# A change to a kernel

A Trainium2 kernel in raw Bass. Each change is traced through the code before it is run; then its result is given, and at the end why.

## The inputs

From the reference program:

~~~python
D_MODEL = 2048
BATCH = 1
SEQ = 256
DEPTH = 1
MIX_WIDTH = D_MODEL
DIFF_WIDTH = MIX_WIDTH // 2
MLA_WIDTH = MIX_WIDTH - DIFF_WIDTH
DIFF_HEAD_DIM = 64
DIFF_V_DIM = 2 * DIFF_HEAD_DIM
DIFF_HEADS = DIFF_WIDTH // DIFF_V_DIM
DIFF_ROT_DIM = DIFF_HEAD_DIM // 4
ROPE_THETA = 500000.0
LAMBDA_INIT_STD = 0.1
MLA_V_DIM = 128
MLA_HEADS = MLA_WIDTH // MLA_V_DIM
MLA_NOPE_DIM = 128
MLA_ROPE_DIM = 64
MLA_ROPE_THETA = 10000.0
Q_LORA_RANK = D_MODEL // 4
KV_LORA_RANK = D_MODEL // 8
D_FF = 4 * D_MODEL
Q_BLOCK = 128
NORM_EPS = 1e-6
N_MOD = 6
DIFF_Q_COLS = DIFF_HEADS * 2 * DIFF_HEAD_DIM
DIFF_K_COLS = DIFF_HEADS * 2 * DIFF_HEAD_DIM
DIFF_V_COLS = DIFF_HEADS * DIFF_V_DIM
IN_COLS = DIFF_Q_COLS + DIFF_K_COLS + DIFF_V_COLS + Q_LORA_RANK + KV_LORA_RANK + MLA_ROPE_DIM
FOX_HEADS = 8
FOX_HEAD_DIM = 128
FOX_WIDTH = FOX_HEADS * FOX_HEAD_DIM
NSA_HEADS = 8
NSA_KV_GROUPS = 2
NSA_HPG = NSA_HEADS // NSA_KV_GROUPS
NSA_QK_DIM = 192
NSA_V_DIM = 128
CMP_BLOCK = 32
def setup_inputs(seed=0):
    out = dict(first_inputs(seed))
    for name, value in second_inputs(seed + 1).items():
        if name != "x":
            out[name + "_2"] = value
    return out
def setup_inputs(seed=0):
    import zlib
    import numpy as np
    out = dict(_drawn_inputs(seed))
    spreads = {}
    factors = {'g_norm_mix': 8.0,
     'lambda_q1': 200.0,
     'lambda_k1': 64.0,
     'lambda_q2': 8.0,
     'lambda_k2': 8.0,
     'g_diff_sub': 6.597,
     'g_q_a': 8.0,
     'g_kv_a': 8.0,
     'g_norm_ffn': 3.283,
     'norm_attn_2': 5.527,
     'fox_f_bias_2': 64.0,
     'fox_q_gain_2': 8.0,
     'fox_k_gain_2': 8.0,
     'nsa_q_gain_2': 8.0,
     'nsa_kc_gain_2': 8.0,
     'nsa_ks_gain_2': 8.0,
     'nsa_kw_gain_2': 8.0,
     'cmp_pe_k_2': 8.0,
     'cmp_pe_v_2': 42.794,
     'norm_ffn_2': 4.033}
    for name, (base, spread) in spreads.items():
        noise = np.random.default_rng([zlib.crc32(name.encode()), seed]).standard_normal(out[name].shape)
        drawn = base * np.exp(spread * noise) if base else spread * noise
        out[name] = __import__('jax').numpy.asarray(drawn.astype(out[name].dtype))
    for name, factor in factors.items():
        out[name] = (out[name] * factor).astype(out[name].dtype)
    return out
~~~

## The kernel

This version passes the check below. Parts that the changes do not touch are left out, as marked.

~~~python
from contextlib import ExitStack
import numpy as np
import concourse.bass as bass
from concourse import mybir
F32 = mybir.dt.float32
F32R = mybir.dt.float32r
I32 = mybir.dt.int32
U8 = mybir.dt.uint8
ACT = mybir.ActivationFunctionType
ALU = mybir.AluOpType
AX = mybir.AxisListType.X
P = 128
D = 2048
KD = D // P
T = 256
NT = T // P
CW = 512
# ... lines 18 to 20 left out
HEADS = 8
DIFF_W = 1024
Q_LORA, KV_LORA, ROPE_M, ROPE_D = 512, 256, 64, 16
IN1 = 3 * DIFF_W + Q_LORA + KV_LORA + ROPE_M
# ... lines 25 to 30 left out
HALF1 = FF1 // 2
FOX_W = 1024
# ... lines 33 to 37 left out
GB0 = GA0 + D
GROUPS, HPG = 2, 4
CMP, STRIDE, NB, HID = 32, 16, 15, 256
ROWS = GROUPS * NB
FOX_SCALE = 128.0 ** -0.5
# ... lines 43 to 48 stand in the diff
PI_IN = 3.1415925
class At:
    def __init__(self, k, m=0, i=0):
        self.k, self.m, self.i = k, m, i
    def __add__(self, d):
        return At(self.k + d, self.m, self.i)
    def times(self, f, base=0):
        return At(self.k * f + base, self.m * f, self.i)
    def slot(self, ring):
        assert self.m % ring == 0
        return self.k % ring
    def round(self, ring):
        return At(self.k // ring, self.m // ring, self.i)
    def val(self, d=0):
        return self.i * self.m + (self.k + d) if self.m else self.k + d
    def known(self):
        return self.m == 0
# ... lines 66 to 89 left out
def build(nc, A, out):
    ctx = ExitStack()
    with ctx:
        sems = {}
        def S(name):
            if name not in sems:
                sems[name] = ctx.enter_context(nc.semaphore(name))
            return sems[name]
        def sb(name, shape, dt=F32):
            return ctx.enter_context(nc.sbuf_tensor(name, shape, dt))
        ident = sb("ident", [P, P])
        upper = sb("upper", [P, P])
        ones = sb("ones", [P, P])
        vecA = sb("vecA", [P, P])
        vecB = sb("vecB", [P, 72])
        modT = sb("modT", [P, 96])
# ... lines 106 to 123 left out
        h_hi = sb("h_hi", [P, KD, T], F32R)
        h_lo = sb("h_lo", [P, KD, T], F32R)
        used = []
        def place(name, shape, dt, kib):
            size = int(np.prod(shape[1:])) * 4
            with ExitStack() as s:
                if kib:
                    s.enter_context(nc.sbuf_tensor(name + "_under", [P, int(kib * 1024)], U8))
# ... lines 132 to 138 stand in the diff
        pos_i = place("pos_i", [P, NT], I32, 17)
        pos_f = place("pos_f", [P, NT], F32, 17.125)
# ... lines 141 to 149 left out
        proj = place("proj", [P, NT, IN1], F32, 28)
# ... lines 151 to 153 left out
        dqT = place("dqT", [P, HEADS, T], F32, 59)
        dkT = place("dkT", [P, HEADS, T], F32, 67)
        o_tok = place("o_tok", [P, NT, DIFF_W], F32, 28)
        osq = place("osq", [P, NT, DIFF_W], F32, 75)
# ... lines 158 to 173 stand in the diff
        gtmp = [place(f"gtmp{b}", [P, CW], F32, 68 + 2 * b) for b in range(2)]
        gfin = [place(f"gfin{c}", [P, CW], F32, kib) for c, kib in enumerate((64, 66, 72, 82))]
# ... lines 176 to 222 left out
        acc = [ctx.enter_context(nc.psum_tensor(f"acc{b}", [P, NT, CW], F32)) for b in range(2)]
        tp = [ctx.enter_context(nc.psum_tensor(f"tp{b}", [P, CW], F32)) for b in range(2)]
# ... lines 225 to 242 left out
        for nk in ([KD] * 8 + [4] * 3 + [2] * 4 + [KD] * 4 + ([KD] * 8 + [32] * 4) * 2 + [KD] * 7 + [KD] * 7
                   + [KD] * 3 + [KD, 8, KD, 8] * 4 + [KD] * 4
                   + [KD] * (2 * GRP2[0]) + [4 * GRP2[0]] * 4 + [KD] * (2 * GRP2[1]) + [4 * GRP2[1]] * 4):
# ... lines 246 to 263 left out
        tp_full = [S(f"tp_full{b}") for b in range(2)]
        tp_free = [S(f"tp_free{b}") for b in range(2)]
# ... lines 266 to 278 left out
        def load_chunk(ring, w, row0, col, width, nk, h, L, between=None):
# ... lines 280 to 303 left out
        def act_halves(act, nk, width, h, L, after=None, macs=0):
# ... lines 305 to 310 left out
        def dve_halves(dve, nk, width, h, L, after=None, macs=0, mac=None):
            nh = -(-nk // 2)
# ... lines 313 to 320 left out
        def pe_halves(pe, nk, width, h, a, st_hi, st_lo, before=None, after=None):
# ... lines 322 to 338 left out
        def pe_transposes(pe, use, blocks):
            b, r = use.slot(2), use.round(2)
            if not r.known() or r.k:
                pe.wait_ge(tp_free[b], r.val())
# ... lines 343 to 345 left out
            last.then_inc(tp_full[b], 1)
        def uses_before(upto, b):
            return (upto + 1 - b) // 2
        def tp_wait(eng, use):
            eng.wait_ge(tp_full[use.slot(2)], use.round(2).val(1))
            return tp[use.slot(2)], tp_free[use.slot(2)]
        block = ctx.enter_context(nc.Block())
        @block.sync
        def _(sp):
            n = Counts()
            ring = Ring(sp)
# ... lines 357 to 363 stand in the diff
                nonlocal macs_so_far
# ... lines 365 to 368 left out
            def weights(w, chunks, nk, row0=0, col0=0, uniform=None, widths={}, macs=0):
                nonlocal macs_so_far
                nh, nl = -(-nk // 2), -(-nk // 4) + macs
                where = mac_after(nk, macs)
                def chunk(c):
                    def between(q, L):
                        if q in where:
                            ada(c.times(macs, macs_so_far) + where.index(q), L)
                            return True
                    load_chunk(ring, w, row0, c.times(CW, col0).val(), widths.get(c.k, CW) if c.known() else CW, nk,
                               c.times(nh, n.half), c.times(nl, n.load), between)
                chunk_loop(sp, chunks, chunks if uniform is None else uniform, chunk,
                           lambda i: ring.enter(i, {lo_done.name: 2 * nh, mac_done.name: 2 * macs}), ring.leave)
# ... lines 382 to 396 stand in the diff
            assert macs_so_far == 6 * KD
            w2 = A["w_in_2"][0]
            weights(w2, 7, KD, uniform=6, widths={6: HEADS})
            weights(w2, 7, KD, col0=NSA0, uniform=6, widths={6: NSA_W - 6 * CW})
            w1k = A["cmp_w1_k_2"][0].rearrange("(l d) h -> d l h", d=QH)
            w1v = A["cmp_w1_v_2"][0].rearrange("(l d) h -> d l h", d=P)
# ... lines 403 to 443 left out
        def _(pool):
# ... lines 445 to 463 left out
            for lo, width, base in ((0, P, 0), (P, T, P)):
                for tile, fill in ((dist, NEG), (cmask, -NEG)):
                    last = nc.gpsimd.affine_select(out=tile[:, lo:lo + width], in_=tile[:, lo:lo + width],
                                                   pattern=[[-1, width]], compare_op=ALU.is_ge, fill=fill, base=base,
# ... lines 468 to 473 stand in the diff
            link(nc.gpsimd.memset(maskc[:], 1.0))
# ... lines 475 to 478 left out
            pool.sem_inc(S("cmp_masks"), 1)
        @block.scalar
        def _(act):
            n = Counts()
            link = Chain(act, S("act_order"))
            act.dma_start(rowsA[0:96, :], A["b_ada"][0].rearrange("(r c) -> r c", c=P)).then_inc(S("rowsA_loaded"), 16)
            act.dma_start(rowsA[96:112, :], A["c"][0].rearrange("(r c) -> r c", c=P)).then_inc(S("rowsA_loaded"), 16)
            act.dma_start(rowsA[112:128, :], A["g_norm_mix"][0].rearrange("(r c) -> r c", c=P)).then_inc(
# ... lines 487 to 489 left out
            for t, vec in enumerate(("lambda_q1", "lambda_k1", "lambda_q2", "lambda_k2")):
                act.dma_start(lams[:, t, :], A[vec].partition_broadcast(P).rearrange("p a b -> p (a b)")).then_inc(
# ... lines 492 to 531 left out
            def scaled(tag, chunks):
                for c in chunks:
                    cols = slice(c * CW, (c + 1) * CW)
# ... lines 535 to 572 left out
            def weights(chunks, nk, drain, uniform=None, widths={}, first=None, late=None, macs=0, leave_last=False,
                        during={}):
                nh, nl = -(-nk // 2), -(-nk // 4) + macs
                def chunk(c):
                    def after(j):
                        if c.known() and c.k == 0:
                            if first:
                                first(j)
                        elif j == min(1, nh - 1):
                            drain(c + -1)
                        elif j == 3 and late:
                            late(c + -1)
                        if c.known() and c.k in during:
                            during[c.k](j)
                    act_halves(act, nk, widths.get(c.k, CW) if c.known() else CW, c.times(nh, n.half),
                               c.times(nl, n.load), after, macs)
                chunk_loop(act, chunks, chunks if uniform is None else uniform, chunk)
                if not leave_last:
                    drain(At(chunks - 1))
                    if late:
                        late(At(chunks - 1))
                n.half += nh * chunks
                n.load += nl * chunks
                n.acc += chunks
            def copy_out(dst, nk, widths={}, rstd=None):
                nh, half0, acc0 = -(-nk // 2), n.half, n.acc
# ... lines 599 to 626 left out
            nc.scalar.activation(lsq[:], proj[:, :, LAT0:LAT0 + Q_LORA + KV_LORA], ACT.Square).then_inc(
# ... lines 628 to 630 left out
            for p in range(3):
                bank, free = tp_wait(act, At(use + p))
                if p >= 2:
                    act.wait_ge(S("lat_ready"), p - 1)
                for kk in range(2):
                    k = 2 * p + kk
                    g = gain("g_q_a", k) if k < 4 else gain("g_kv_a", k - 4)
                    last = nc.scalar.activation(pd[1][:, p % 2, kk, :], bank[:, kk * T:(kk + 1) * T], ACT.Copy, scale=g)
                last.then_inc(free, 1)
            use += 3
            for u in range(8):
                if (use + u) % 2 == 0:
                    bank, free = tp_wait(act, At(use + u))
                    dst, scale = (dqT, DIFF_SCALE) if u < 4 else (dkT, 1.0)
                    nc.scalar.activation(dst[:, 2 * (u % 4):2 * (u % 4) + 2, :].rearrange("p a b -> p (a b)"),
                                         bank[:], ACT.Copy, scale=scale).then_inc(free, 1)
            use += 8 + 1
            for i in range(HEADS + 1):
                if i < HEADS:
                    act.wait_ge(S("diff_max"), i + 1)
                    for c in range(2):
                        for t in range(NT):
# ... lines 653 to 656 left out
                if i >= 1:
                    h = i - 1
                    bank, free = tp_wait(act, At(use + h))
                    if h >= 2:
                        act.wait_ge(S("diff_pv"), h - 1)
                    nc.scalar.activation(pdT[h % 2][:].rearrange("p a b -> p (a b)"), bank[:], ACT.Copy).then_inc(free, 1)
# ... lines 663 to 673 left out
            for u in range(4):
                bank, free = tp_wait(act, At(use + u))
# ... lines 676 to 680 left out
            for u in range(12):
                if (use + u) % 2 == 0:
                    bank, free = tp_wait(act, At(use + u))
                    g = u // 4
                    dst, parts, scale = ((qnT, P, MLA_SCALE), (qrT, 64, MLA_SCALE), (knT, P, 1.0))[g]
                    nc.scalar.activation(dst[0:parts, 2 * (u % 4):2 * (u % 4) + 2, :].rearrange("p a b -> p (a b)"),
# ... lines 687 to 692 stand in the diff
                    for t in range(NT):
                        k = 2 * i + t
# ... lines 695 to 700 stand in the diff
                    if h >= 2:
                        act.wait_ge(S("mla_pv"), h - 1)
                    nc.scalar.activation(pmT[h % 2][:].rearrange("p a b -> p (a b)"), bank[:], ACT.Copy).then_inc(free, 1)
# ... lines 704 to 718 stand in the diff
                if 1 <= j < 5:
                    o1_piece(j + 3)
            def squares_of_x1(c):
# ... lines 722 to 728 stand in the diff
                if not (c.known() and c.k == 0):
                    tp_wait(act, c.times(2, ff_use - 1))
                a = c + ff_acc
                nc.scalar.activation(relu[:], acc[a.slot(2)][:], ACT.Relu).then_inc(acc_free[a.slot(2)], 2)
            def f_hi_out(c):
                for b in range(2):
                    bank, _ = tp_wait(act, c.times(2, ff_use + b))
                    nc.scalar.activation(f_hi[:, bass.ds(c.times(4).val(2 * b), 2), :],
                                         bank[:].rearrange("p (a b) -> p a b", a=2), ACT.Copy).then_inc(
                                             S("f_hi_done"), 1)
            for part in range(2):
                ff_use, ff_half, ff_acc = use + 8 * (part == 0), n.half, n.acc
                weights(8, KD, relu_drain, late=f_hi_out, macs=0 if part else 2, leave_last=True, first=first_chunk(
# ... lines 742 to 748 stand in the diff
                    elif j == 3:
                        f_hi_out(At(7))
                    elif j == 4 and part == 1:
# ... lines 752 to 759 stand in the diff
                def mix2_squares(c):
# ... lines 761 to 763 left out
                def during_next(c):
# ... lines 765 to 770 left out
                            mix2_piece(2 * c + (j - 10) // 2)
# ... lines 772 to 777 stand in the diff
                elif j == 3:
# ... lines 779 to 791 left out
            def fox_turned(u):
                bank, free = tp_wait(act, At(fox_use + u))
# ... lines 794 to 796 left out
            def square_part(j):
                if 2 <= j < 6:
# ... lines 799 to 801 left out
                    t, cols = j % 2, slice((j - 2) // 2 * FOX_W, ((j - 2) // 2 + 1) * FOX_W)
# ... lines 803 to 1060 left out
        def _(dve):
# ... lines 1062 to 1066 left out
            def scaled(tag, chunks):
                for c in chunks:
                    cols = slice(c * CW, (c + 1) * CW)
                    V.tensor_scalar(xs[:, 1, cols], x[:, 1, cols], stat[:, 7:8], None, ALU.mult).then_inc(
                        S(tag + "_xs1"), 1)
            def norm(tag):
                dve.wait_ge(S(tag + "_sumsq"), 4)
                token_sums(stat[:, 0:2], 0)
                V.tensor_scalar(stat[:, 2:4], stat[:, 0:2], 1.0 / D, EPS, ALU.mult, ALU.add).then_inc(S(tag + "_var"), 1)
                dve.wait_ge(S(tag + "_std"), 1)
                link(V.reciprocal(stat[:, 6:8], stat[:, 4:6]))
                dve.sem_inc(S(tag + "_rstd"), 1)
                scaled(tag, range(2))
            bank, free = tp_wait(dve, At(0))
            V.tensor_copy(vecA[:], bank[:, 0:P]).then_inc(free, 1)
            dve.wait_ge(free, 1)
            dve.sem_inc(S("vec_made"), 1)
            dve.wait_ge(S("c_sigmoid"), 1)
# ... lines 1085 to 1096 stand in the diff
                    V.scalar_tensor_tensor(a[:], w, c_k, a[:], ALU.mult, ALU.add).then_inc(S("mac_done"), 1)
            def one_mac():
                nonlocal macs_so_far
# ... lines 1100 to 1105 left out
            def mod_column(g, use):
                bank, free = tp_wait(dve, At(use))
                link(V.tensor_tensor(modT[:, g * KD:(g + 1) * KD], bank[:, 0:KD], vecA[:, g * KD:(g + 1) * KD], ALU.add))
                dve.sem_inc(free, 1)
            def norm_scale(k, m, g):
                link(V.scalar_tensor_tensor(gmod[:, k * KD:(k + 1) * KD], modT[:, m:m + KD], 1.0, g, ALU.add, ALU.mult))
                dve.sem_inc(S("mod_made"), 1)
# ... lines 1113 to 1183 left out
            def weights(chunks, nk, drain, uniform=None, widths={}, first=None, late=None, macs=0, leave_last=False,
                        during={}):
                nonlocal macs_so_far
                nh, nl = -(-nk // 2), -(-nk // 4) + macs
                def chunk(c):
                    def after(j):
                        if c.known() and c.k == 0:
                            if first:
                                first(j)
                        elif j == min(1, nh - 1):
                            drain(c + -1)
                        elif j == 3 and late:
                            late(c + -1)
                        if c.known() and c.k in during:
                            during[c.k](j)
                    dve_halves(dve, nk, widths.get(c.k, CW) if c.known() else CW, c.times(nh, n.half),
                               c.times(nl, n.load), after, macs, lambda o, L: mac(c.times(macs, macs_so_far) + o, L))
                chunk_loop(dve, chunks, chunks if uniform is None else uniform, chunk)
                if not leave_last:
                    drain(At(chunks - 1))
                    if late:
                        late(At(chunks - 1))
                n.half += nh * chunks
                n.load += nl * chunks
                n.acc += chunks
                macs_so_far += macs * chunks
            def copy_out(dst, nk, widths={}, rstd=None):
                nh, half0, acc0 = -(-nk // 2), n.half, n.acc
# ... lines 1212 to 1247 left out
            def rope_early(j):
# ... lines 1249 to 1252 left out
                if j in (3, 5):
                    lo = 0 if j == 3 else DIFF_W
                    rope(proj[:, :, lo:lo + DIFF_W].rearrange("p t (h d) -> p t h d", d=64), ROPE_D // 2, cosd, sind, 16, rt)
            w7 = {7: IN1 - 7 * CW}
            use = 4
            weights(8, KD, copy_out(proj, KD, w7), uniform=6, widths=w7, macs=2, during={6: rope_early},
# ... lines 1259 to 1265 stand in the diff
                link(V.tensor_reduce(stat[:, 2 * k:2 * k + 2], lsq[:, :, lo:lo + width], AX, ALU.add))
                link(V.tensor_scalar(stat[:, 2 * k:2 * k + 2], stat[:, 2 * k:2 * k + 2], 1.0 / width, EPS,
                                     ALU.mult, ALU.add))
            dve.sem_inc(S("lat_var"), 1)
            kr = proj[:, :, IN1 - ROPE_M:IN1].rearrange("p t (h d) -> p t h d", h=1)
# ... lines 1271 to 1277 left out
            dve.sem_inc(S("lat_normed"), 1)
            for p in range(3):
                u = At(use + p)
                dve.wait_ge(tp_free[u.slot(2)], u.round(2).val(1))
                split_sbuf(pd[1][:, p % 2], c_hi[:, 2 * p:2 * p + 2, :], c_lo[:, 2 * p:2 * p + 2, :], S("lat_ready"))
            use += 3
            for u in range(8):
                if (use + u) % 2 == 1:
                    bank, free = tp_wait(dve, At(use + u))
                    dst, scale = (dqT, DIFF_SCALE) if u < 4 else (dkT, 1.0)
                    V.tensor_scalar(dst[:, 2 * (u % 4):2 * (u % 4) + 2, :].rearrange("p a b -> p (a b)"),
                                    bank[:], scale, None, ALU.mult).then_inc(free, 1)
            use += 8
            bank, free = tp_wait(dve, At(use))
            V.tensor_copy(krT[:], bank[0:64, 0:T]).then_inc(free, 1)
            use += 1
            for i in range(HEADS + 2):
                if 1 <= i <= HEADS:
                    h = i - 1
                    dve.wait_ge(S("diff_exp"), i)
# ... lines 1298 to 1327 left out
            def o_variance(j):
                link(V.tensor_scalar(rcp[:, 0:16], rcp[:, 0:16], 1.0 / P, EPS, ALU.mult, ALU.add))
                dve.sem_inc(S("o_var"), 1)
# ... lines 1331 to 1336 left out
                                ALU.mult).then_inc(S("o_normed"), 1)
# ... lines 1338 to 1345 stand in the diff
            for u in range(12):
                if (use + u) % 2 == 1:
                    bank, free = tp_wait(dve, At(use + u))
                    dst, parts, scale = ((qnT, P, MLA_SCALE), (qrT, 64, MLA_SCALE), (knT, P, 1.0))[u // 4]
# ... lines 1350 to 1352 left out
            o1_piece = split_piece(oT, h_hi, h_lo, "o1")
            for i in range(HEADS + 2):
# ... lines 1355 to 1370 left out
                if i >= 2:
# ... lines 1372 to 1388 stand in the diff
                        gate_there(use)
                    dve.wait_ge(half_used, c.times(nh, half0).val(nh))
# ... lines 1391 to 1397 stand in the diff
                        last = V.tensor_tensor(x[:, t, cols], x[:, t, cols], gtmp[t][:], ALU.add)
                    last.then_inc(ready, 1)
                return drain
# ... lines 1401 to 1410 stand in the diff
            ffc = 0
            def square_drain(c):
                a = c + ff_acc
                dve.wait_ge(acc_free[a.slot(2)], a.round(2).times(2).val(2))
                V.tensor_tensor(relu[:], relu[:], relu[:], ALU.mult).then_inc(S("relu_squared"), 1)
            def f_lo_out(c):
                r = c + ffc
                for b in range(2):
                    dve.wait_ge(S("f_hi_done"), r.times(2).val(b + 1))
                    cols, u = bass.ds(c.times(4).val(2 * b), 2), c.times(2, ff_use + b)
                    V.tensor_tensor(f_lo[:, cols, :], tp[u.slot(2)][:].rearrange("p (a b) -> p a b", a=2),
                                    f_hi[:, cols, :].bitcast(F32), ALU.subtract).then_inc(tp_free[u.slot(2)], 1)
            for part in range(2):
                ff_use, ff_acc = use + 8 * (part == 0), n.acc
                during_ff1 = (first_chunk(lambda: norm("ff"), modulated("ff", use), lambda: scaled("ff", range(2, 4))) if part == 0 else
                              lambda j: x_drain(At(3)) if j == 1 else None)
                weights(8, KD, square_drain, late=f_lo_out, macs=0 if part else 2, leave_last=True, first=during_ff1)
                use = ff_use + 16
                def during_ff2(j):
                    if j == 1:
# ... lines 1431 to 1443 stand in the diff
                    cols = slice(c * CW, (c + 1) * CW)
                    for t in range(NT):
                        last = V.tensor_tensor(x[:, t, cols], x[:, t, cols], gfin[c][:], ALU.mult)
# ... lines 1447 to 1455 left out
                weights(4, HALF1 // P, x_drain, first=during_ff2, leave_last=True, uniform=0,
# ... lines 1457 to 1485 left out
            def finish_x3(j):
                if 2 <= j < 6:
                    t, cols = j % 2, slice((j - 2) // 2 * (D // 2), ((j - 2) // 2 + 1) * (D // 2))
# ... lines 1489 to 1497 left out
            def head_sums(j):
                if 4 <= j < 8:
                    dve.wait_ge(S("fox_squares"), j - 3)
                    t, part = j % 2, (j - 4) // 2
# ... lines 1502 to 1504 left out
            def during_v(j):
# ... lines 1506 to 1511 left out
                if 2 <= j < 6:
                    t, part = j % 2, (j - 2) // 2
# ... lines 1514 to 1814 left out
            for g, size in enumerate(GRP2):
# ... lines 1816 to 1864 left out
                x_drain = add_to_x(4 * size, S("y_ready") if last_group else None)
# ... lines 1866 to 1868 left out
        def _(pe):
            n = Counts()
            MM, TR = nc.tensor.matmul, pe_transposes
# ... lines 1872 to 1877 left out
            def ada_sum(g, use):
                a, u = acc_ada[g], At(use)
                b = u.slot(2)
                pe.wait_ge(tp_free[b], u.round(2).val())
                pe.wait_ge(S("mac_done"), (g + 1) * KD)
                for k in range(KD):
                    last = MM(tp[b][:, k:k + 1], a[:, k * P:(k + 1) * P], ones[:, 0:1], start=True, stop=True)
                last.then_inc(tp_full[b], 1)
# ... lines 1886 to 1904 left out
            def prepared(tag):
                return (lambda j: pe.wait_ge(S(tag + "_ready"), j + 1)), None
# ... lines 1907 to 1918 left out
            def weights(chunks, nk, st_hi, st_lo, uniform=None, widths={}, first=(None, None), late=None, during={}):
                nh = -(-nk // 2)
                def chunk(c):
                    is_first = c.known() and c.k == 0
                    def after(j):
                        if is_first:
                            if first[1]:
                                first[1](j)
                        elif j == 1 and late:
                            late(c + -1)
                        if c.known() and c.k in during:
                            during[c.k](j)
                    before = first[0] if is_first else None
                    pe_halves(pe, nk, widths.get(c.k, CW) if c.known() else CW, c.times(nh, n.half), c + n.acc,
                              st_hi, st_lo, before, after)
                chunk_loop(pe, chunks, chunks if uniform is None else uniform, chunk)
                n.half += nh * chunks
                n.acc += chunks
# ... lines 1937 to 1942 left out
            for p in range(3):
                TR(pe, At(use + p), grid(proj, LAT0 + 2 * p * P))
            use += 3
            for u in range(8):
                TR(pe, At(use + u), grid(proj, 2 * u * P))
            use += 8
            TR(pe, At(use), [((slice(0, 64), slice(t * P, (t + 1) * P)), proj[:, t, IN1 - ROPE_M:IN1]) for t in range(NT)])
            use += 1
            for b in range(2):
                pe.wait_ge(tp_free[b], uses_before(use, b))
            for i in range(HEADS + 2):
                if i < HEADS:
# ... lines 1955 to 1966 left out
                if i >= 2:
                    h = i - 2
                    u = At(use + h)
                    pe.wait_ge(tp_free[u.slot(2)], u.round(2).val(1))
# ... lines 1971 to 1980 left out
            pe.wait_ge(S("o_normed"), NT)
# ... lines 1982 to 1989 stand in the diff
                step = (QH, QH, T)[u // 4]
                return [((slice(0, width), slice(kk * T + t * P, kk * T + (t + 1) * P)),
                         src[:, t, (2 * (u % 4) + kk) * step + base:(2 * (u % 4) + kk) * step + base + width])
                        for kk in range(2) for t in range(NT)]
            for u in range(12):
                TR(pe, At(use + u), head_pair(u))
# ... lines 1996 to 2001 stand in the diff
                        pe.wait_ge(S("mla_exp"), i - 1)
                    for t in range(NT):
                        dst = acc[i % 2][:, 0, t * T:(t + 1) * T]
# ... lines 2005 to 2010 stand in the diff
                    TR(pe, At(use + h), grid(pm[h % 2], 0))
                if i >= 2:
                    h = i - 2
                    u = At(use + h)
                    pe.wait_ge(tp_free[u.slot(2)], u.round(2).val(1))
                    if h >= 2:
                        pe.wait_ge(S("mla_o"), h - 1)
                    for kk in range(2):
                        last = MM(sc[h % 2][:, 0:T], kv_tok[:, kk, h * T + P:(h + 1) * T], pmT[h % 2][:, kk, :],
# ... lines 2020 to 2040 stand in the diff
            def turn_relu(c):
                r = c + ffc
                pe.wait_ge(S("relu_squared"), r.val(1))
                for b in range(2):
                    TR(pe, c.times(2, ff_use + b), grid(relu, 2 * b * P))
            def wait_hidden(upto):
                for b in range(2):
                    pe.wait_ge(tp_free[b], uses_before(upto, b))
            for part in range(2):
                ff_use = use + 8 if part == 0 else use
                weights(8, KD, h_hi, h_lo, late=turn_relu, first=modulated("ff", use) if part == 0 else (None, None))
                use = ff_use + 16
                all_split = use
                def before(j):
                    if j in (0, HALF1 // P // 2 - 2):
                        wait_hidden(all_split - (2 if j == 0 else 0))
# ... lines 2057 to 2068 stand in the diff
                weights(4, HALF1 // P, f_hi, f_lo, uniform=0, first=(before, during_ff2),
                        during={c + 1: turn_gained(c) for c in range(3)} if part else {})
# ... lines 2071 to 2308 left out
~~~

## The check

Each version is built for the chip and then run in the instruction-level simulator with its race detector on. The run must end, and the outputs must be finite and agree with the reference within bounds. A version can fail by a data race, a semaphore race, a deadlock, NaN or inf, wrong values, a read of memory that it has not written, or a refusal by the build. The simulator fills memory that was never written with NaN and refuses most reads of bytes that still belong to an earlier tile. The race detector takes semaphore waits and drains, with what follows from them, as order. Queue order serves between TensorE's matmuls and transposes, except in the row-tile case below; on another engine it does not order a compute instruction's write after an earlier compute instruction's read, whatever the distance. It also counts as data races, when nothing orders them, two engines on one PSUM bank and 32-partition quadrant, reads included; two matmuls from different row tiles of one tiling mode into one bank and quadrant; and two Pool instructions in which different Q7 cores both read or both write the same 16 partitions, the cores being counted from each operand's start partition. A wait on an engine's compute instruction covers its earlier compute instructions. Most reads of SBUF or PSUM bytes last written under another tensor's name are refused, padding included.

## Change 1, to the kernel above

~~~diff
--- before.py
+++ after.py
@@ -43,6 +43,8 @@
 NSA_SCALE = 192.0 ** -0.5
 SLOPES = [float(2.0 ** (-8.0 * (h + 1) / HEADS)) for h in range(HEADS)]
 GRP2 = (6, 5)
+ADA_ORDER = (0, 1, 3, 2, 4, 5)
+GATE_M, GATE_F = 3, 5
 CAUSAL = P + T
 ROUND = 12582912.0
 PI2 = (6.28125, float(np.float32(0.0019350051879882812)), float(np.float32(2 * np.pi - 6.28125 - 0.0019350051879882812)))
@@ -132,7 +134,7 @@
                 t = s.enter_context(nc.sbuf_tensor(name, shape, dt))
             used.append((kib + size / 1024, name))
             return t
-        acc_ada = [place(f"acc_ada{g}", [P, D], F32, kib) for g, kib in enumerate((0, 8, 0, 8, 44, 75))]
+        acc_ada = [place(f"acc_ada{g}", [P, D], F32, kib) for g, kib in enumerate((0, 8, 0, 8, 44, 74))]
         lams = place("lams", [P, 4, 64], F32, 40)
         rowsA = place("rowsA", [P, P], F32, 16)
         rowsB = place("rowsB", [96, P], F32, 16.5)
@@ -158,16 +160,15 @@
         pd = [place(f"pd{b}", [P, 2, NT, T], F32, 75 + 4 * b) for b in range(2)]
         pdT = [place(f"pdT{b}", [P, 2, T], F32, (40, 55.25)[b]) for b in range(2)]
         q_tok = place("q_tok", [P, NT, 1536], F32, 44)
-        kv_tok = place("kv_tok", [P, NT, D], F32, 59)
+        kv_tok = place("kv_tok", [P, NT, D], F32, 60)
         qnT = place("qnT", [P, HEADS, T], F32, 28)
         knT = place("knT", [P, HEADS, T], F32, 36)
-        qrT = place("qrT", [64, HEADS, T], F32, 75)
-        krT = place("krT", [64, T], F32, 83)
+        qrT = place("qrT", [64, HEADS, T], F32, 76)
+        krT = place("krT", [64, T], F32, 58.5)
         pm = [place(f"pm{b}", [P, NT, T], F32, 16 + 2 * b) for b in range(2)]
         pmT = [place(f"pmT{b}", [P, 2, T], F32, 20 + 2 * b) for b in range(2)]
-        rt2 = place("rt2", [P, 4, NT * 8 * 32], F32, 75)
-        gate_b = place("gate_b", [P, D], F32, 74)
-        dgt = place("dgt", [P, 4, P], F32, 72)
+        rt2 = place("rt2", [P, 4, NT * 8 * 32], F32, 76)
+        gate_m = place("gate_m", [P, D], F32, 52)
         f_hi = place("f_hi", [P, HALF1 // P, T], F32R, 0)
         f_lo = place("f_lo", [P, HALF1 // P, T], F32R, 32)
         relu = place("relu", [P, NT, CW], F32, 64)
@@ -357,7 +358,7 @@
             mac_done = S("mac_done")
             macs_so_far = 0
             def ada(m, L):
-                group, k = m.k // KD, At(m.k % KD, m.m, m.i)
+                group, k = ADA_ORDER[m.k // KD], At(m.k % KD, m.m, m.i)
                 src = A["w_ada"][0][bass.ds(k.times(P).val(), P), group * D:(group + 1) * D]
                 ring(L, raw[:, L.slot(RING)].rearrange("p a b -> p (a b)"), src, mac_done, m + 1)
             def ada_loads(count):
@@ -382,15 +383,23 @@
                 n.half += nh * chunks
                 n.load += nl * chunks
                 macs_so_far += macs * chunks
+            def gate_bias(position, nth):
+                group = ADA_ORDER[position]
+                sp.wait_ge(S("gate_zero"), nth)
+                sp.dma_start(acc_ada[position][0:1, :],
+                             A["b_ada"][0][group * D:(group + 1) * D].rearrange("(r c) -> r c", r=1)).then_inc(
+                                 S("gate_bias"), 16)
             ada_loads(RING)
             sp.dma_start(x[:], A["x"][0].rearrange("(t p) d -> p t d", p=P)).then_inc(S("x_loaded"), 16)
             ada_loads(2 * KD - RING)
             weights(A["w_in"][0], 8, KD, uniform=6, widths={7: IN1 - 7 * CW}, macs=2)
+            gate_bias(GATE_M, 1)
             ada_loads(HEADS + 1)
             weights(A["w_q_b"][0], 3, 4, uniform=0, macs=1)
             weights(A["w_kv_b"][0], 4, 2, uniform=0, macs=1)
             ada_loads(HEADS)
             weights(A["w_out"][0], 4, KD, macs=2)
+            gate_bias(GATE_F, 2)
             for part in range(2):
                 weights(A["w_ff1"][0], 8, KD, col0=part * HALF1, macs=0 if part else 2)
                 weights(A["w_ff2"][0], 4, HALF1 // P, row0=part * HALF1)
@@ -468,6 +477,10 @@
                                                    channel_multiplier=1)
                     link(last)
             pool.sem_inc(S("masks_made"), 1)
+            pool.wait_ge(S("mod_made"), 1)
+            nc.gpsimd.memset(acc_ada[GATE_M][:], 0.0).then_inc(S("gate_zero"), 1)
+            pool.wait_ge(S("mla_pv"), HEADS)
+            nc.gpsimd.memset(acc_ada[GATE_F][:], 0.0).then_inc(S("gate_zero"), 1)
             pool.wait_ge(S("cmp_in"), 1)
             link(nc.gpsimd.iota(distc[:], pattern=[[P, NT], [-STRIDE, NB]], base=1 - CMP, channel_multiplier=1,
                                 allow_small_or_imprecise_dtypes=True))
@@ -687,6 +700,9 @@
                                          bank[0:parts, :], ACT.Copy, scale=scale).then_inc(free, 1)
             use += 12
             o1_piece = split_piece(oT, h_hi, "o1")
+            def gate_rows(gate, q):
+                bank, free = tp_wait(act, At(use + q))
+                nc.scalar.activation(gate[:, q * CW:(q + 1) * CW], bank[:], ACT.Copy).then_inc(free, 1)
             for i in range(HEADS + 1):
                 if i < HEADS:
                     act.wait_ge(S("mla_max"), i + 1)
@@ -695,6 +711,11 @@
                         last = nc.scalar.activation(pm[i % 2][:, t, :], acc[i % 2][:, 0, t * T:(t + 1) * T], ACT.Exp,
                                                     bias=mxs[:, 32 + k:33 + k], accum_out=sums[:, 32 + k:33 + k])
                     last.then_inc(S("mla_exp"), 1)
+                if i < 2:
+                    for q in (2 * i, 2 * i + 1):
+                        gate_rows(gate_m, q)
+                    if i == 1:
+                        use += 4
                 if i >= 1:
                     h = i - 1
                     bank, free = tp_wait(act, At(use + h))
@@ -704,15 +725,6 @@
                     if h < 4:
                         o1_piece(h)
             use += HEADS
-            def gate_rows():
-                nonlocal use
-                for q in range(4):
-                    bank, free = tp_wait(act, At(use + q))
-                    nc.scalar.activation(gate_b[:, q * CW:(q + 1) * CW], bank[:], ACT.Copy).then_inc(free, 1)
-                use += 4
-            def at_last(j, nh, do):
-                if j == nh - 1:
-                    do()
             def split(j):
                 if j == 1:
                     act.wait_ge(S("mla_o"), HEADS)
@@ -722,7 +734,7 @@
                 act.wait_ge(S("x1_ready"), c.k + 1)
                 chunk_squares("ff", c.k)
             weights(4, KD, lambda c: None, late=squares_of_x1, uniform=0, macs=2,
-                    first=lambda j: (split(j), at_last(j, KD // 2, gate_rows)))
+                    first=split)
             use += 1
             def relu_drain(c):
                 act.wait_ge(half_used, c.times(8, ff_half).val(8))
@@ -742,7 +754,7 @@
                     lambda: (act.wait_ge(S("mod_made"), 2), norm("ff")),
                     modulated("ff", use, gmod[:, KD:2 * KD], modT[:, 3 * KD:4 * KD]),
                     lambda: scaled("ff", range(2, 4))) if part == 0 else None)
-                use = ff_use + 16 + (part == 0)
+                use = ff_use + 16
                 def during_ff2(j):
                     if j == 1:
                         relu_drain(At(7))
@@ -752,8 +764,8 @@
                         for c in range(4):
                             act.dma_start(gfin[c][:], A["g_final"][c * CW:(c + 1) * CW].partition_broadcast(P)).then_inc(
                                 S("gfin_loaded"), 16)
-                    elif j == HALF1 // P // 2 - 1 and part == 0:
-                        gate_rows()
+                    elif 6 <= j < 10 and part == 0:
+                        gate_rows(acc_ada[GATE_F], j - 6)
                 def final_squares(c):
                     act.wait_ge(S("x2_ready"), 5 + c)
                     chunk_squares("fin", c)
@@ -772,6 +784,8 @@
                     return after
                 weights(4, HALF1 // P, lambda c: None, first=during_ff2, uniform=0,
                         during={c + 1: during_next(c) for c in range(3)} if part else {})
+                if part == 0:
+                    use += 4
             def first_fox(j):
                 if j == 2:
                     final_squares(3)
@@ -1085,12 +1099,14 @@
             link(V.tensor_tensor(cT[:], stat[:, 0:16], vecA[:, 96:112], ALU.mult))
             macs_so_far = 0
             def mac(m, L):
-                group, k = m.k // KD, At(m.k % KD, m.m, m.i)
-                a = acc_ada[group]
+                position, k = m.k // KD, At(m.k % KD, m.m, m.i)
+                a = acc_ada[position]
                 dve.wait_ge(raw_loaded[L.slot(RING)], L.round(RING).times(16).val(16))
                 w = raw[:, L.slot(RING)].rearrange("p a b -> p (a b)")
                 c_k = cT[:, bass.ds(k.val(), 1)]
-                if k.known() and k.k == 0:
+                if k.known() and k.k == 0 and position in (GATE_M, GATE_F):
+                    dve.wait_ge(S("gate_bias"), 16 if position == GATE_M else 32)
+                if k.known() and k.k == 0 and position not in (GATE_M, GATE_F):
                     V.tensor_scalar(a[:], w, c_k, None, ALU.mult).then_inc(S("mac_done"), 1)
                 else:
                     dve.wait_ge(S("mac_done"), m.val())
@@ -1259,7 +1275,7 @@
                     first=first_chunk(lambda: None, modulated("mix", use)))
             all_drained("proj_made")
             use += 8
-            mod_column(2, use)
+            mod_column(3, use)
             use += 1
             dve.wait_ge(S("lat_squares"), 1)
             for k, (lo, width) in enumerate(((0, Q_LORA), (Q_LORA, KV_LORA))):
@@ -1338,8 +1354,6 @@
             weights(3, 4, copy_out(q_tok, 4), uniform=0, macs=1, during={2: o_sums})
             weights(4, 2, copy_out(kv_tok, 2), uniform=0, macs=1, first=o_variance,
                     during={c: lambda j, c=c: o_scaled(c - 2) for c in (2, 3)})
-            mod_column(3, use)
-            use += 1
             all_drained("mla_drained")
             rope(q_tok[:].rearrange("p t (h d) -> p t h d", d=QH)[:, :, :, P:QH], ROPE_M // 2, cosm, sinm, HEADS, rt2)
             dve.sem_inc(S("mla_made"), 1)
@@ -1372,17 +1386,11 @@
                     h = i - 2
                     dve.wait_ge(S("mla_pv"), h + 1)
                     V.tensor_copy(oT[:, HEADS + h, :], sc[h % 2][:, 0:T]).then_inc(S("mla_o"), 1)
-            use += HEADS
-            def gate_diagonals(group, tag, ks):
-                for k in ks:
-                    if k >= 4:
-                        dve.wait_ge(S(tag + "_spread"), k - 3)
-                    V.tensor_scalar(dgt[:, k % 4, :], ident[:], modT[:, group * KD + k:group * KD + k + 1], None,
-                                    ALU.mult).then_inc(S(tag + "_diag"), 1)
+            use += 4 + HEADS
             def gate_there(upto):
                 for b in range(2):
                     dve.wait_ge(tp_free[b], uses_before(upto, b))
-            def add_gated(nk, ready):
+            def add_gated(nk, ready, gate):
                 nh, half0, acc0 = nk // 2, n.half, n.acc
                 def drain(c):
                     if c.known() and c.k == 0:
@@ -1391,7 +1399,7 @@
                     a = c + acc0
                     cols = bass.ds(c.times(CW).val(), CW)
                     for t in range(NT):
-                        V.tensor_tensor(gtmp[t][:], acc[a.slot(2)][:, t, :], gate_b[:, cols], ALU.mult).then_inc(
+                        V.tensor_tensor(gtmp[t][:], acc[a.slot(2)][:, t, :], gate[:, cols], ALU.mult).then_inc(
                             acc_free[a.slot(2)], 1)
                     dve.wait_ge(acc_free[a.slot(2)], a.round(2).times(2).val(2))
                     for t in range(NT):
@@ -1401,10 +1409,7 @@
             def split(j):
                 if 1 <= j < 5:
                     o1_piece(j + 3)
-            gate_m_parts = {j: range(2 * j - 2, KD if j == 7 else 2 * j) for j in range(1, 8)}
-            use += 4
-            weights(4, KD, add_gated(KD, S("x1_ready")), macs=2,
-                    first=lambda j: (split(j), gate_diagonals(2, "gate_m", gate_m_parts.get(j, ()))))
+            weights(4, KD, add_gated(KD, S("x1_ready"), gate_m), macs=2, first=split)
             mod_column(4, use)
             use += 1
             norm_scale(1, 4 * KD, vecB[:, 0:KD])
@@ -1431,13 +1436,9 @@
                         square_drain(At(7))
                     elif j == 3:
                         f_lo_out(At(7))
-                    elif j == 4 and part == 0:
-                        mod_column(5, ff_use + 16)
-                    elif j >= 8 and part == 0:
-                        gate_diagonals(5, "gate_f", (2 * j - 16, 2 * j - 15))
                 if part == 0:
-                    use += 5
-                x_drain = add_gated(HALF1 // P, S("x2_ready"))
+                    use += 4
+                x_drain = add_gated(HALF1 // P, S("x2_ready"), acc_ada[GATE_F])
                 def gained(c):
                     dve.wait_ge(S("gfin_loaded"), 64)
                     dve.wait_ge(S("fin_sumsq"), c + 1)
@@ -1982,8 +1983,6 @@
             for u in range(4):
                 TR(pe, At(use + u), grid(o_tok, 2 * u * P))
             use += 4
-            ada_sum(3, use)
-            use += 1
             pe.wait_ge(S("mla_made"), 1)
             def head_pair(u):
                 src, base, width = ((q_tok, 0, P), (q_tok, P, 64), (kv_tok, 0, P))[u // 4]
@@ -1996,6 +1995,13 @@
             use += 12
             for b in range(2):
                 pe.wait_ge(tp_free[b], uses_before(use, b))
+            def gate_sum(position, use, q):
+                u = At(use + q)
+                pe.wait_ge(tp_free[u.slot(2)], u.round(2).val())
+                if q == 0:
+                    pe.wait_ge(S("mac_done"), (position + 1) * KD)
+                MM(tp[u.slot(2)][:], ones[:], acc_ada[position][:, q * CW:(q + 1) * CW], start=True, stop=True).then_inc(
+                    tp_full[u.slot(2)], 1)
             for i in range(HEADS + 2):
                 if i < HEADS:
                     if i >= 2:
@@ -2005,6 +2011,11 @@
                         MM(dst, qnT[:, i, t * P:(t + 1) * P], knT[:, i, :], start=True, stop=False)
                         last = MM(dst, qrT[:, i, t * P:(t + 1) * P], krT[:], start=False, stop=True)
                     last.then_inc(S("mla_scores"), 1)
+                if i < 2:
+                    for q in (2 * i, 2 * i + 1):
+                        gate_sum(GATE_M, use, q)
+                    if i == 1:
+                        use += 4
                 if 1 <= i <= HEADS:
                     h = i - 1
                     pe.wait_ge(S("mla_probs"), i)
@@ -2020,21 +2031,7 @@
                                   start=kk == 0, stop=kk == 1)
                     last.then_inc(S("mla_pv"), 1)
             use += HEADS
-            def gate_spread(tag, ks, use):
-                for k in ks:
-                    u = At(use + k // 4)
-                    if k % 4 == 0:
-                        pe.wait_ge(tp_free[u.slot(2)], u.round(2).val())
-                    pe.wait_ge(S(tag + "_diag"), k + 1)
-                    MM(tp[u.slot(2)][:, k % 4 * P:(k % 4 + 1) * P], ones[:], dgt[:, k % 4, :], start=True,
-                       stop=True).then_inc(S(tag + "_spread"), 1)
-                    if k % 4 == 3:
-                        pe.wait_ge(S(tag + "_spread"), k + 1)
-                        pe.sem_inc(tp_full[u.slot(2)], 1)
-            gate_use = use
-            weights(4, KD, h_hi, h_lo, first=(prepared("o1")[0],
-                                              lambda j: gate_spread("gate_m", (2 * j, 2 * j + 1), gate_use)))
-            use += 4
+            weights(4, KD, h_hi, h_lo, first=prepared("o1"))
             ada_sum(4, use)
             use += 1
             ffc = 0
@@ -2057,12 +2054,10 @@
                 def during_ff2(j):
                     if j == 1:
                         turn_relu(At(7))
-                    elif j == 4 and part == 0:
-                        ada_sum(5, all_split)
-                    elif j >= 8 and part == 0:
-                        gate_spread("gate_f", (2 * j - 16, 2 * j - 15), all_split + 1)
+                    elif 4 <= j < 8 and part == 0:
+                        gate_sum(GATE_F, all_split, j - 4)
                 if part == 0:
-                    use += 5
+                    use += 4
                 def turn_gained(c):
                     return lambda j: (turn_x("x_gained", all_split, 2 * c + (j - 8) // 2)
                                       if j in (8, 10) else None)
~~~

### Trace

1. Hunks in order.
 - `ADA_ORDER`, `GATE_M, GATE_F = 3, 5`: new constants.
 - `acc_ada`: position 5 moves from 75 to 74 KiB.
 - Placements: `kv_tok` 59→60, `qrT` 75→76, `krT` 83→58.5, `rt2` 75→76; `gate_b` and `dgt` removed, `gate_m` added at 52.
 - sync `ada`: group permuted; `gate_bias` DMAs into row 0 of `acc_ada[3]` and `acc_ada[5]`, semaphores `gate_zero`, `gate_bias`.
 - Pool: two memsets, after `mod_made` 1 and `mla_pv` 8.
 - ACT: `gate_rows` copies four banks to `gate_m` in MLA trips 0 and 1, and to `acc_ada[5]` in ff2; `use` counts change.
 - DVE: `mac` accumulates onto the bias for gates; `mod_column(3)` early; `mod_column` 3 and 5 and the diagonals removed; `add_gated` takes `gate`.
 - PE: `ada_sum(3)`, `ada_sum(5)` and `gate_spread` removed; `gate_sum` added.

2. Order of the macs. The loads run 32, then 8·2 = 16 (48), 9+3+4 = 16 (64), 8+4·2 = 16 (80), 8·2 = 16 (96). Positions end at 16, 32, 48, 64, 80, 96. Position 2 now carries group 3 and is done at 48, which suits `mod_column(3, use)`: it writes `modT[48:64]` with the bias `vecA[48:64]`. Position 3 carries group 2 and ends at 64, the value `gate_sum` waits for: (3+1)·16. The numbering agrees.

3. Can the `gate_bias` waits be met by the wrong increments? DVE waits 16, then 32. The second DMA waits `gate_zero` 2, whose memset waits `mla_pv` 8. PE reaches `mla_pv` only after `gate_sum` has waited `mac_done` 64, and that follows DVE's wait for 16. The first sixteen increments are therefore in before the second DMA starts. Closed by `pool.wait_ge(S("mla_pv"), HEADS)`.

4. Is the first gate memset safe against `acc_ada[1]`, also at 8..16 KiB? `mod_column` waits for the PE bank, then `norm_scale` raises `mod_made`. The PE sum has then read `acc_ada[1]`. That part closes. Other tenants of 8..16 KiB may stand in left-out placements, so they are not judged.

5. Is `gate_sum` legal and correct? `ones` as stationary [128,128] and a [128,512] moving slice give one full bank of column sums replicated over 128 partitions. Since the bias is in row 0 only, each sum is bias plus contributions. One bank per matmul keeps the Trainium skill's PSUM limit of 512 fp32. Use counts: PE, ACT and DVE each add 4 for `gate_m` in MLA and 4 in ff2; PE and DVE each drop their `ada_sum(3)`/`mod_column(3)` use, and ACT starts the phase from a count whose setting lines are partly left out.

6. The placements, in KiB. `proj` has IN1 = 3072+512+256+64 = 3904 columns; 2·3904·4 = 31232 bytes = 30.5 KiB, so 28..58.5. `krT` is 256·4 = 1024 bytes, so 58.5..59.5 on partitions 0 to 63. `dqT` is 8·256·4 = 8 KiB at 59, so 59..67. `gate_m` is 2048·4 = 8 KiB, so 52..60. `q_tok` is 44..56, `kv_tok` 60..76, `qrT` 76..84. Two questions arise: `krT` against `dqT` over 59..59.5, and `krT` against `gate_m` over 58.5..59.5.

7. `krT` against `dqT`. The overlap of 512 bytes is `dqT[0:64, 0, 0:128]`: head 0, the first 128 tokens. `dqT` heads 0 and 1 are written by `dst[:, 2 * (u % 4):2 * (u % 4) + 2, :]` at u = 0. DVE's `use` there is 4+8+1+3 = 16, so u = 0 is even and belongs to ACT. After u = 7, DVE does `V.tensor_copy(krT[:], bank[0:64, 0:T])` for use 24, slot 0.

8. Is that order fixed? The PE transpose for use 24 waits `tp_free[0]` up to use 22, which is ACT's u = 6. A wait on that instruction covers ACT's earlier u = 0. DVE then waits `tp_full`. So the `krT` write always comes after the `dqT` write: no race there, but the bytes 59..59.5 on partitions 0 to 63 now hold `krT` values under the name `krT`.

9. Who reads `dqT` afterwards? PE then runs `for b in range(2): pe.wait_ge(tp_free[b], uses_before(use, b))`, which includes the `krT` copy's `.then_inc(free, 1)`. The diff loop that follows begins with the scores of head 0. The matmul lines are left out, but `dqT` is the transposed, scaled diff query whose sole visible purpose is those scores; its head 0 with tokens 0 to 127 on partitions 0 to 63 (the first 64-wide component) must be an operand. No printed line writes `dqT` again in between. The read is ordered after the overwrite and meets bytes last written under another tensor's name. In the former placement `krT` lay at 83..84, clear of `dqT`.

10. `krT` against `gate_m`. `gate_rows(gate_m, 3)` writes 58..60 KiB in ACT trip 1. PE scores for heads 2 to 7 still read `krT[:]`. PE trip 2 waits `mla_exp` 1, which comes before ACT's gate rows of trip 1. The `tp_free` wait for the q = 3 bank comes only with that trip's transpose, after the head 2 scores. ACT's write and the head 2 read are unordered, a race, and later heads read foreign bytes. This fault lies later in the program.

11. Remaining places. `gate_m` over `q_tok` 52..56: `gate_sum` follows all head transposes on PE, and ACT waits its `tp_full`, so those reads are over. `acc_ada[5]` at 74..82 overlaps `kv_tok` and `qrT`, whose PE reads end by `mla_pv` 8, the value Pool waits for. In ff2, ACT's `gate_rows` overwrites `acc_ada[5]` columns only after the matmul of the same columns has raised `tp_full`. Those close.

12. Weighing. Two faults come from `krT` at 58.5. The one against `dqT` holds on every schedule and is met in diff attention head 0, well before MLA trip 2, where the race with `gate_m` occurs. The forecast is a refused read of `dqT` bytes that belong to `krT`; the race is the later alternative.

Verdict before the run: it reads memory that it has not written, or goes out of bounds (chance of passing: 3 in 100).

### Result

The version read memory that it had not written, or went out of bounds.

~~~text
RuntimeError: Attempt to read data for sbuf tensor dqT (id: 80) accessed memory that's potentially conflicting with
  - krT (line 134, 
~~~

## Trying a fix

Steps 7 to 9 found it: `dqT` (id 80), read over `krT`, placed from line 134; the message is cut there. Step 10 shares the line. `krT` needs bytes clear of both. Also, ACT's unchanged count still includes the removed `ada_sum(3)` use.

~~~diff
--- before.py
+++ after.py
@@ -165,5 +165,4 @@
         knT = place("knT", [P, HEADS, T], F32, 36)
         qrT = place("qrT", [64, HEADS, T], F32, 76)
-        krT = place("krT", [64, T], F32, 58.5)
         pm = [place(f"pm{b}", [P, NT, T], F32, 16 + 2 * b) for b in range(2)]
         pmT = [place(f"pmT{b}", [P, 2, T], F32, 20 + 2 * b) for b in range(2)]
@@ -692,4 +691,5 @@
             n.load += HEADS
             use += 1
+            use -= 1
             for u in range(12):
                 if (use + u) % 2 == 0:
@@ -1306,5 +1306,7 @@
             use += 8
             bank, free = tp_wait(dve, At(use))
-            V.tensor_copy(krT[:], bank[0:64, 0:T]).then_inc(free, 1)
+            link(V.tensor_copy(h_hi[0:64, KD - 1, :], bank[0:64, 0:T]))
+            V.tensor_tensor(h_lo[0:64, KD - 1, :], bank[0:64, 0:T], h_hi[0:64, KD - 1, :].bitcast(F32),
+                            ALU.subtract).then_inc(free, 1)
             use += 1
             for i in range(HEADS + 2):
@@ -2010,5 +2012,7 @@
                         dst = acc[i % 2][:, 0, t * T:(t + 1) * T]
                         MM(dst, qnT[:, i, t * P:(t + 1) * P], knT[:, i, :], start=True, stop=False)
-                        last = MM(dst, qrT[:, i, t * P:(t + 1) * P], krT[:], start=False, stop=True)
+                        for part, end in ((h_hi, False), (h_lo, True)):
+                            last = MM(dst, qrT[:, i, t * P:(t + 1) * P], part[0:64, KD - 1, :].bitcast(F32),
+                                      start=False, stop=end)
                     last.then_inc(S("mla_scores"), 1)
                 if i < 2:
~~~

Block 15 of `h_hi` and `h_lo` is likely idle from the `w_in` matmuls until `split` after `mla_o` 8, so the key's high and low parts cost no space. PE and DVE reach the twelve transposes at use 37; ACT's unprinted advance must still give 38, hence `use -= 1`. The risks are that inferred count, an unprinted use of block 15 or `krT`, and the other moved placements. Chance of passing: 66 in 100.

The patched version passed the check.

The run confirms the patch as a whole in the simulator; the patched version was not run on a chip. It cures the fault: the key leaves the bytes of `dqT`, and those of `gate_m`, so step 10's race goes too. It gives up a separate `krT` and adds a third score matmul per tile. No run tested `use -= 1` alone, and that count and the idle block 15 were inferred through left-out lines.

## Why change 1 failed

The rule that decides is the check's own: most reads of bytes last written under another tensor's name are refused. Before the change, `krT` at 83..84 lay clear of both `dqT` and `dkT`, which together end at 75. The overwrite is real and ordered, so a chip would use wrong queries too (by the code; not run).

The trace in hindsight. Steps 6 to 9 decided it, and they hold. Step 9 rested on left-out score lines; the message confirms a read of `dqT` over `krT`, but does not show which line reads.

Step 5 left a likely second fault unfound. In the kernel before the change, ACT's count had to agree with PE's 38 at the twelve head pairs. PE and DVE now reach 37 there, and no hunk of change 1 lowers ACT's count before that loop. The fix called ACT's advance unprinted, but its own hunk prints `use += 1` just before the loop; only parts of the rest of ACT's count are left out. The patched version lowers it with `use -= 1` and passes; the failing run stopped before that point, so the slip itself was not seen (inferred through left-out lines).

Step 10's race was not reached.

To carry over. When a buffer is moved to another offset, list every tenant of its new bytes that is still to be read when the buffer is first written, including ones placed by unchanged lines such as `dqT`, and every tenant that may write those bytes before the buffer's last read, such as `gate_m`. When a shared-bank use is removed on some engines, recount it on every engine.
